# A change to a kernel

A Trainium2 kernel in raw Bass. Each change is traced through the code before it is run; then its result is given, and at the end why.

## The inputs

From the reference program:

~~~python
D_MODEL = 1024
BATCH = 1
SEQ = 512
DEPTH = 1
CHUNK = 64
Q_BLOCK = 128
EPS = 1e-6
NEG_INF = -1e30
MLA_HEADS = 8
MLA_Q_RANK = 384
MLA_KV_RANK = 256
MLA_NOPE_DIM = 64
MLA_ROPE_DIM = 32
MLA_V_DIM = 64
ROPE_BASE = 10000.0
SWA_Q_HEADS = 16
SWA_KV_HEADS = 2
SWA_GROUP = SWA_Q_HEADS // SWA_KV_HEADS
SWA_HEAD_DIM = 64
SWA_WINDOW = 128
SWA_WINDOW_CHUNKS = SWA_WINDOW // CHUNK
REL_BUCKETS = 32
REL_MAX_DIST = 128
D_FF = 2816
N_BRANCHES = 2
IN_SIZES = (MLA_Q_RANK, MLA_KV_RANK, MLA_ROPE_DIM,
            SWA_Q_HEADS * SWA_HEAD_DIM, SWA_KV_HEADS * SWA_HEAD_DIM, SWA_KV_HEADS * SWA_HEAD_DIM)
D_IN = sum(IN_SIZES)
IN_SPLIT_POINTS = tuple(int(s) for s in np.cumsum(IN_SIZES)[:-1])
MLA_OUT = MLA_HEADS * MLA_V_DIM
SWA_OUT = SWA_Q_HEADS * SWA_HEAD_DIM
kernel_name = "chunk_causal_hybrid_mla_swa_block"
_drawn_inputs = setup_inputs
def setup_inputs(seed: int = 0) -> dict:
    key = jax.random.key(seed)
    ks = jax.random.split(key, 24)
    def dense(k, fan_in, fan_out):
        return jax.random.normal(k, (DEPTH, fan_in, fan_out), jnp.float32) * fan_in ** -0.5
    def gain(k, dim):
        return 1.0 + 0.01 * jax.random.normal(k, (DEPTH, dim), jnp.float32)
    return {
        "x": jax.random.normal(ks[0], (BATCH, SEQ, D_MODEL), jnp.float32),
        "ffn1_norm": gain(ks[1], D_MODEL),
        "ffn1_w1": dense(ks[2], D_MODEL, D_FF),
        "ffn1_w3": dense(ks[3], D_MODEL, D_FF),
        "ffn1_w2": dense(ks[4], D_FF, D_MODEL),
        "mix_norm": gain(ks[5], D_MODEL),
        "w_in": dense(ks[6], D_MODEL, D_IN),
        "mla_q_norm": gain(ks[7], MLA_Q_RANK),
        "mla_w_uq": dense(ks[8], MLA_Q_RANK, MLA_HEADS * (MLA_NOPE_DIM + MLA_ROPE_DIM)),
        "mla_kv_norm": gain(ks[9], MLA_KV_RANK),
        "mla_w_ukv": dense(ks[10], MLA_KV_RANK, MLA_HEADS * (MLA_NOPE_DIM + MLA_V_DIM)),
        "rel_table": 0.5 * jax.random.normal(ks[11], (REL_BUCKETS, SWA_Q_HEADS), jnp.float32),
        "swa_sinks": 0.5 * jax.random.normal(ks[12], (DEPTH, SWA_Q_HEADS), jnp.float32),
        "w_gate": dense(ks[13], D_MODEL, N_BRANCHES * D_MODEL),
        "w_o_mla": dense(ks[14], MLA_OUT, D_MODEL),
        "w_o_swa": dense(ks[15], SWA_OUT, D_MODEL),
        "w_out": dense(ks[16], D_MODEL, D_MODEL),
        "ffn2_norm": gain(ks[17], D_MODEL),
        "ffn2_w1": dense(ks[18], D_MODEL, D_FF),
        "ffn2_w3": dense(ks[19], D_MODEL, D_FF),
        "ffn2_w2": dense(ks[20], D_FF, D_MODEL),
        "final_norm": 1.0 + 0.01 * jax.random.normal(ks[21], (D_MODEL,), jnp.float32),
    }
def setup_inputs(seed=0):
    import zlib
    import numpy as np
    out = dict(_drawn_inputs(seed))
    spreads = {}
    factors = {'ffn1_norm': 8.0,
     'mix_norm': 8.0,
     'mla_q_norm': 22.916,
     'mla_kv_norm': 25.453,
     'swa_sinks': 8.0,
     'ffn2_norm': 47.033,
     'final_norm': 30.078,
     'rel_table': 3.924}
    for name, (base, spread) in spreads.items():
        noise = np.random.default_rng([zlib.crc32(name.encode()), seed]).standard_normal(out[name].shape)
        drawn = base * np.exp(spread * noise) if base else spread * noise
        out[name] = __import__('jax').numpy.asarray(drawn.astype(out[name].dtype))
    for name, factor in factors.items():
        out[name] = (out[name] * factor).astype(out[name].dtype)
    return out
~~~

## The kernel

This version passes the check below. Parts that the changes do not touch are left out, as marked.

~~~python
import concourse.bass as bass
from concourse import mybir
from contextlib import ExitStack
import numpy as np
D, S, FF = 1024, 512, 2816
P = 128
KD = D // P
EPS = 1e-6
CHUNK = 64
NC = S // CHUNK
TT = S // P
NEG = -1e30
QR, KVR, ROPE, NOPE, VD = 384, 256, 32, 64, 64
MH = 8
SH, SKV, SD = 16, 2, 64
SG = SH // SKV
BUCKETS, MAX_DIST = 32, 128
BAND = 2 * CHUNK
NDIST = BAND + CHUNK - 1
PARTS = (8, 8, 6)
UNIT = 8 * P
STAGED, SPLIT = 4, 2
U_KS, U_VS, U_QS, U_LAT, U_KPE, U_UK, U_UV, U_UQ, U_GATE, U_OA, U_OB, U_OUT, U_MIX = (
    0, 1, 2, 10, 15, 16, 17, 18, 21, 37, 41, 49, 57)
G_QS, G_LAT, G_SUM, G_SPREAD, G_KPE, G_UK, G_UV, G_UQ, G_GATE, G_OA, G_OB, G_OUT, G_MIX = (
# ... lines 26 to 29 left out
UNITS = FFN2_U + FFN_UNITS
W_STEPS, M_STEPS = NC * 2, MH * TT
STEPS = W_STEPS + M_STEPS
def fillers():
    def halves(kind, t):
        return [(kind, t, 0), (kind, t, 1)]
    pieces = (halves("latent", 0) + halves("latent", 1) + halves("latent", 2) + [("sum", 0, "kv")]
# ... lines 37 to 39 left out
                 ("spread", 0, "q"), ("uv", 0, 0), ("round", 0, "q"), ("uv", 1, 0), ("rest", 0, "q"), ("uv", 2, 0),
                 ("uv", 3, 0), ("uq", 0, 0)])
    later = [("uq", h, 0) for h in range(1, MH)]
# ... lines 43 to 50 stand in the diff
            while at < len(todo) and (spent + cost[todo[at][0]] / 2) * steps < total * (n + 1):
                spent += cost[todo[at][0]]
                plan[-1].append(todo[at])
# ... lines 54 to 77 left out
def trunk_layer(nc, x_t, gains, ffn1_w1, ffn1_w3, ffn1_w2, ffn2_w1, ffn2_w3, ffn2_w2, w_in, w_kpe, w_uk,
# ... lines 79 to 82 left out
    bias_rows = nc.dram_tensor("bias_rows", [SH, CHUNK, NDIST], f32)
    with ExitStack() as ctx:
        def sb(name, shape, dt=f32, scope=ctx):
            return scope.enter_context(nc.sbuf_tensor(name, shape, dt))
        def sem(name):
            return ctx.enter_context(nc.semaphore(name))
# ... lines 89 to 94 left out
        rms = sb("rms", [P, S])
        acc = sb("acc", [P, 2, S])
        sq = sb("sq", [P, 2, S])
        diag = sb("diag", [P, TT, P])
        var, rstd, corr, minus_half = (sb(n, [P, TT]) for n in ("var", "rstd", "corr", "minus_half"))
        gain = sb("gain", [P, 4 * KD + 5, 1])
        idn = sb("idn", [P, P])
        one = sb("one", [P, P])
        rope_sb = sb("rope_sb", [P, S])
        mask_sb = sb("mask_sb", [P, P])
        bias = sb("bias", [P, SG // 2, SKV, BAND])
        sink = sb("sink", [P, 2, 4])
# ... lines 107 to 113 left out
            hot = sb("hot", [BUCKETS, NDIST], f32, ffn)
            rel = sb("rel", [BUCKETS, SH], f32, ffn)
            rel_rows = sb("rel_rows", [SH, NDIST], f32, ffn)
# ... lines 117 to 129 left out
        qs = sb("qs", [P, SG // 2, NC, 2, CHUNK], f32, mix)
        ks = sb("ks", [P, SKV, CHUNK + S], f32, mix)
        vband = sb("vband", [P, NC, P], f32, mix)
# ... lines 133 to 135 left out
        vs_t = probs[:, :, :].rearrange("p a b -> p (a b)")[:, 0:CHUNK + S]
        gsum = probs
        bank = [ctx.enter_context(nc.psum_tensor(f"bank{b}", [P, S], f32)) for b in range(8)]
        O_BANK, S_BANK, T_BANK, RMS_BANK, SUM_BANK = 2, 4, 6, 6, 7
        def filler_bank(r):
            return bank[(3, 0, 1)[(r - G_LAT[0]) % 3]]
        staged_in = [sem(f"staged_in{n}") for n in range(STAGED)]
# ... lines 143 to 150 stand in the diff
        rstd_step, diag_ready = sem("rstd_step"), sem("diag_ready")
        rms_banked, rms_ready = sem("rms_banked"), sem("rms_ready")
        tanh_done, silu_step, h_hi_done, h_ready = sem("tanh_done"), sem("silu_step"), sem("h_hi_done"), sem("h_ready")
        rel_banked, rel_copied, rows_out, bias_in = sem("rel_banked"), sem("rel_copied"), sem("rows_out"), sem("bias_in")
        lat_hi_done, lat_ready = sem("lat_hi_done"), sem("lat_ready")
        kpe_step, kpe_ready, ks_clear = sem("kpe_step"), sem("kpe_ready"), sem("ks_clear")
        vband_banked, vband_ready = sem("vband_banked"), sem("vband_ready")
        q_nope, q_ready = sem("q_nope"), sem("q_ready")
        s_ready, s_step, max_ready, exp_done = sem("s_ready"), sem("s_step"), sem("max_ready"), sem("exp_done")
        den_step, swa_rden = sem("den_step"), sem("swa_rden")
        swa_probs, mla_probs = sem("swa_probs"), sem("mla_probs")
        t_ready, t_read, pv_done, o_read = sem("t_ready"), sem("t_read"), sem("pv_done"), sem("o_read")
        swa_hi_done, swa_ready = sem("swa_hi_done"), sem("swa_ready")
# ... lines 164 to 170 stand in the diff
        norm_width = (D, D, KVR, QR, D, D)
        summed_at = {NORM_X1: (ss_ready, 1), NORM_MIX: (ss_ready, 2), NORM_KV: (grp_ready, MIX_G + G_SUM["kv"] + 1),
                     NORM_Q: (grp_ready, MIX_G + G_SUM["q"] + 1), NORM_X2: (ss_ready, 3), NORM_OUT: (ss_ready, 4)}
# ... lines 174 to 179 stand in the diff
            for i in range(first):
                body(i)
            if n - last - first == 1:
                body(first)
            elif n - last > first:
                with eng.Fori(first, n - last) as i:
                    body(i)
            for i in range(n - last, n):
                body(i)
# ... lines 189 to 191 left out
        def norm_rows(t):
            return slice(t * P, (t + 1) * P)
# ... lines 194 to 201 left out
        def _(sp):
            def load(src, u, i=0):
                wait_past(sp, lo_done, u - STAGED + 1 + 4 * i)
                cols = int(np.prod(src.shape[1:]))
                sp.dma_start(staged[:, u % STAGED, 0:cols], src).then_inc(staged_in[u % STAGED], 16)
            def ffn_loads(ub, w1, w3, w2):
                f0 = 0
                for nf in PARTS:
                    def up(i):
                        for j in range(2):
# ... lines 212 to 220 stand in the diff
                        for j in range(4):
                            load(w2[4 * i + j, :, f0 * P:(f0 + nf) * P], ub + j, i)
# ... lines 223 to 228 stand in the diff
                for pair in range(SG // 2):
                    src = bass.AP(bias_rows, (2 * pair + half) * CHUNK * NDIST + CHUNK - 1,
                                  [[NDIST - 1, CHUNK], [SG * CHUNK * NDIST, SKV], [1, BAND]])
                    sp.dma_start(bias[half * CHUNK:(half + 1) * CHUNK, pair], src).then_inc(bias_in, 16)
# ... lines 233 to 247 left out
                load(w_uq[t], u + U_UQ + t)
            loop(sp, 4, tiles_of(w_gate, U_GATE))
            loop(sp, 1, tiles_of(w_oa, U_OA))
# ... lines 251 to 267 stand in the diff
                pool.memset(acc[:, n % 2, :], 0.0).then_inc(acc_clear, 1)
            def add_square(n, t, i=0):
                s = sq_base[n] + t
                pool.wait_ge(acc_clear, n + 1)
                pool.wait_ge(sq_done, s + 1 + 4 * i)
                wait_past(pool, acc_done, s + 4 * i)
                pool.tensor_tensor(acc[:, n % 2, :], acc[:, n % 2, :], sq[:, s % 2, :], ALU.add)\
                    .then_inc(acc_done, 1)
# ... lines 276 to 282 left out
            def ffn_program(fb, n, of, bring=None):
                root(of)
                for p, nf in enumerate(PARTS):
                    def hidden_lo(i):
                        for j in range(2):
                            pool.wait_ge(h_hi_done, fb + j + 1 + 2 * i)
                            pool.tensor_tensor(h_lo[:, 2 * i + j, :], hid[:, (fb + j) % 2, :],
                                               h_hi[:, 2 * i + j, :].bitcast(f32), ALU.subtract)\
                                .then_inc(h_ready, 1)
                    loop(pool, nf // 2, hidden_lo)
                    fb += nf
# ... lines 294 to 300 stand in the diff
                pool.dma_start(bias_rows.ap(), src).then_inc(rows_out, 16)
            pool.memset(minus_half[:, :], -0.5).then_inc(half_ready, 1)
            clear_acc(NORM_X1)
# ... lines 304 to 306 left out
            pool.wait_ge(grp_ready, MIX_G)
            pool.memset(ks[:, :, :], 0.0).then_inc(ks_clear, 1)
# ... lines 309 to 315 left out
            def normalise(n):
                alone(swa_probs, n + 1)
                pool.wait_ge(swa_rden, n + 1)
                tiles = probs[:, n % 2, :].rearrange("p (t k) -> p t k", t=4)
                pool.tensor_tensor(tiles, tiles, rden[:, n % 2, :].unsqueeze(2).to_broadcast([P, 4, P]), ALU.mult)\
                    .then_inc(swa_probs, 1)
# ... lines 322 to 349 left out
            def summed_lo(i):
                for j in range(4):
                    pool.wait_ge(sum_hi_done, j + 1 + 4 * i)
                    pool.tensor_tensor(summed[:, 4 * i + j, 1, :], gsum[:, j % 2, :],
                                       summed[:, 4 * i + j, 0, :].bitcast(f32), ALU.subtract).then_inc(sum_ready, 1)
            loop(pool, 2, summed_lo)
            clear_acc(NORM_X2)
# ... lines 357 to 362 stand in the diff
            act.dma_start(hot[:, :], onehot).then_inc(rel_in, 16)
            act.dma_start(rel[:, :], rel_table).then_inc(rel_in, 16)
            def split_hi(u, i=0):
                if isinstance(i, int) and u + 4 * i >= UNITS:
                    return
                act.wait_ge(staged_in[u % STAGED], 16 * (u // STAGED + 1) + 16 * i)
                if u >= SPLIT:
                    act.wait_ge(grp_ready, groups_by(u - SPLIT) + 4 * i)
                else:
                    wait_past(act, grp_ready, u - SPLIT + 1 + 4 * i)
                nc.scalar.activation(w_hi[:, u % SPLIT, :], staged[:, u % STAGED, :], ACT.Copy).then_inc(hi_done, 1)
            def square(n, src, t, i=0):
                s = sq_base[n] + t
                nc.scalar.activation(sq[:, s % 2, :], src, ACT.Square).then_inc(sq_done, 1)
            def square_free(n, t, i=0):
                wait_past(act, acc_done, sq_base[n] + t - 1 + 4 * i)
            def scale_hi(layer, t, i=0):
                k = 4 * i + t
                nc.scalar.activation(xg_hi[:, k, :], x[:, k, :], ACT.Copy,
                                     scale=gain[:, layer * KD + k, :]).then_inc(xg_hi_done, 1)
# ... lines 383 to 389 left out
            def down_tiles(u, g, n, layer, i, final=False):
                for j in range(4):
                    split_hi(u + j + SPLIT, i)
                    if n is None:
                        continue
                    square_free(n, j, i)
                    act.wait_ge(grp_read, g + j + 1 + 4 * i)
# ... lines 397 to 402 stand in the diff
                        up_tile(u, g, fb, 0, i)
                        up_tile(u + 2, g + 2, fb + 1, 1, i)
                    if p == 0:
                        split_hi(u + SPLIT)
                        split_hi(u + 1 + SPLIT)
                        act.wait_ge(grp_read, g + 1)
                        nc.scalar.activation(silu[:, 0, :], a_rms[:, 0, :], ACT.Tanh, scale=0.5).then_inc(tanh_done, 1)
# ... lines 410 to 415 left out
                        loop(act, nf // 2, up)
                    u, g, fb = u + 2 * nf, g + 2 * nf, fb + nf
                    end = p == len(PARTS) - 1
# ... lines 419 to 442 stand in the diff
                if n >= 2:
                    act.wait_ge(t_ready, n - 1)
                if n < W_STEPS:
                    nc.scalar.activation(sinkd[:, n % 2, :], sinkd[:, n % 2, :], ACT.Exp)
                    for t in range(4):
                        e = nc.scalar.activation(probs[:, n % 2, t * P:(t + 1) * P], b[:, t * P:(t + 1) * P], ACT.Exp,
                                                 bias=nmax[:, n % 2, t:t + 1], accum_out=den[:, n % 2, t:t + 1])
                    e.then_inc(exp_done, 1)
                else:
                    keys = query_keys(m_step(n)[1])
                    nc.scalar.activation(probs[:, n % 2, 0:keys], b[:, 0:keys], ACT.Exp, bias=nmax[:, n % 2, 0:1],
                                         scale=M_SCALE, accum_out=den[:, n % 2, 0:1]).then_inc(exp_done, 1)
# ... lines 455 to 479 left out
            def filler(kind, t, part):
# ... lines 481 to 507 left out
                            split_hi(u + w + SPLIT)
                elif kind == "gate" and part == 1:
                    split_hi(u + U_GATE + t + SPLIT)
# ... lines 511 to 517 stand in the diff
            for n in range(STEPS):
                if n >= 1:
# ... lines 520 to 537 left out
            def ob_tiles(i):
                for j in range(4):
                    split_hi(u + U_OB + j + SPLIT, i)
                    act.wait_ge(sum_made, j + 1 + 4 * i)
                    nc.scalar.activation(summed[:, 4 * i + j, 0, :], gsum[:, j % 2, :], ACT.Copy)\
                        .then_inc(sum_hi_done, 1)
# ... lines 544 to 549 stand in the diff
                if isinstance(i, int) and u + 4 * i >= UNITS:
                    return
                dve.wait_ge(hi_done, u + 1 + 4 * i)
                nc.vector.tensor_tensor(w_lo[:, u % SPLIT, :], staged[:, u % STAGED, :],
                                        w_hi[:, u % SPLIT, :].bitcast(f32), ALU.subtract).then_inc(lo_done, 1)
# ... lines 555 to 561 left out
            def variance(n, b, signal):
                dve.wait_ge(*summed_at[n])
                nc.vector.tensor_scalar(var[:, :], b[:, 0:TT], 1.0 / norm_width[n], EPS, ALU.mult, ALU.add)\
                    .then_inc(signal, 1)
            def rstd_columns(n):
                step = 3 * n
                def done(ins):
                    nonlocal step
                    ins.then_inc(rstd_step, 1)
# ... lines 571 to 576 stand in the diff
                done(nc.vector.scalar_tensor_tensor(out=rstd[:, :], in0=corr[:, :], scalar=1.5, in1=rstd[:, :],
                                                    op0=ALU.add, op1=ALU.mult))
                nc.vector.tensor_tensor(diag[:, :, :], idn[:, :].unsqueeze(1).to_broadcast([P, TT, P]),
                                        rstd[:, :].unsqueeze(2).to_broadcast([P, TT, P]), ALU.mult)\
                    .then_inc(diag_ready, 1)
            def read_rms(n):
                dve.wait_ge(rms_banked, spread_at[n])
                nc.vector.tensor_copy(rms[:, :], bank[RMS_BANK][:, :]).then_inc(rms_ready, 1)
                dve.wait_ge(rms_ready, spread_at[n])
# ... lines 586 to 593 left out
            def read_b(g, f, j, i):
                dve.wait_ge(grp_ready, g + 1 + 4 * i)
                dve.wait_ge(silu_step, 2 * f + 2 + 4 * i)
                wait_past(dve, h_ready, f - 1 + 2 * i)
                nc.vector.tensor_tensor(hid[:, j, :], bank[g % 4][:, :], silu[:, j, :], ALU.mult).then_inc(grp_read, 1)
            def up_tile(u, g, f, j, i):
                split_lo(u + SPLIT, i)
                read_a(g, f, j, i)
                split_lo(u + 1 + SPLIT, i)
                read_b(g + 1, f, j, i)
# ... lines 604 to 622 stand in the diff
                        read_rms(n)
                        read_a(g, fb, 0, 0)
                        read_b(g + 1, fb, 0, 0)
                        up_tile(u + 2, g + 2, fb + 1, 1, 0)
                        with dve.Fori(1, nf // 2) as i:
                            up(i)
                    else:
                        loop(dve, nf // 2, up)
                    u, g, fb = u + 2 * nf, g + 2 * nf, fb + nf
                    end = p == len(PARTS) - 1
                    loop(dve, 2, lambda i: down_tiles(u, g, 0.25, layer if end else None, i),
                         last=1 if u + KD == UNITS else 0)
                    u, g = u + KD, g + KD
            split_lo(0)
# ... lines 637 to 676 stand in the diff
                def done(ins):
                    ins.then_inc(s_step, 1)
                    steps[0] += 1
                    dve.wait_ge(s_step, steps[0])
# ... lines 681 to 683 left out
                if n < W_STEPS:
                    c, half = n // 2, n % 2
# ... lines 686 to 703 left out
            def normalise(n):
                def done(ins):
                    ins.then_inc(den_step, 1)
                    dsteps[0] += 1
                    dve.wait_ge(den_step, dsteps[0])
                dve.wait_ge(exp_done, n + 1)
                if n < W_STEPS:
                    if n >= 2:
                        dve.wait_ge(swa_probs, n - 1)
                    done(nc.vector.tensor_tensor(den[:, n % 2, :], den[:, n % 2, :], sinkd[:, n % 2, :], ALU.add))
                    nc.vector.reciprocal(rden[:, n % 2, :], den[:, n % 2, :]).then_inc(swa_rden, 1)
                else:
                    keys = query_keys(m_step(n)[1])
                    if n < W_STEPS + 2:
                        dve.wait_ge(swa_probs, n - 1)
                    done(nc.vector.reciprocal(rden[:, n % 2, 0:1], den[:, n % 2, 0:1]))
                    nc.vector.tensor_scalar(probs[:, n % 2, 0:keys], probs[:, n % 2, 0:keys], rden[:, n % 2, 0:1],
                                            None, ALU.mult).then_inc(mla_probs, 1)
# ... lines 722 to 726 left out
            def filler(kind, t, part):
# ... lines 728 to 793 left out
                elif kind == "gate" and part == 1:
                    gg = g + G_GATE + t
                    dve.wait_ge(grp_ready, gg + 1)
                    nc.vector.tensor_tensor(gates[:, t // 2, t % 2, :], filler_bank(G_GATE + t)[:, :], rms[:, :],
# ... lines 798 to 807 stand in the diff
                if n + 2 < STEPS:
                    scores(n + 2)
# ... lines 810 to 827 left out
            def ob_tiles(i):
                for j in range(4):
# ... lines 830 to 833 left out
                    nc.vector.scalar_tensor_tensor(out=gates[:, k, 1, :], in0=gates[:, k, 1, :], scalar=1.0,
                                                   in1=bank[(g + G_OB + j) % 4][:, :], op0=ALU.add, op1=ALU.mult)\
                        .then_inc(grp_read, 1)
                    dve.wait_ge(grp_read, g + G_OB + j + 1 + 4 * i)
                    wait_past(dve, sum_ready, j - 1 + 4 * i)
                    nc.vector.tensor_tensor(gsum[:, j % 2, :], gates[:, k, 0, :], gates[:, k, 1, :], ALU.add)\
                        .then_inc(sum_made, 1)
            loop(dve, 2, ob_tiles, first=1)
            loop(dve, 2, lambda i: down_tiles(u + U_OUT, g + G_OUT, 0.5, 2, i))
# ... lines 843 to 853 stand in the diff
                wh, wl = w_hi[:, u % SPLIT, w_cols], w_lo[:, u % SPLIT, w_cols]
                nc.tensor.matmul(o, wh, hi, start=start, stop=False)
                nc.tensor.matmul(o, wh, lo, start=False, stop=False)
                return nc.tensor.matmul(o, wl, hi, start=False, stop=stop)
            def unit_ready(u, i=0):
                pe.wait_ge(lo_done, u + 1 + 4 * i)
            def bank_free(g, i=0):
                wait_past(pe, grp_read, g - 3 + 4 * i)
                return bank[g % 4]
            def product(u, g, src, nk, i=0, arrive=None):
                unit_ready(u, i)
                o = bank_free(g, i)[:, :]
                for k in range(nk):
                    if arrive:
# ... lines 868 to 900 stand in the diff
                    else:
# ... lines 902 to 916 stand in the diff
                if n < 2:
                    pe.wait_ge(vband_ready, 2)
                    pe.wait_ge(grp_read, g + G_QS + 4 * (n + 1))
                else:
                    pe.wait_ge(exp_done, n - 1)
                if n < W_STEPS:
                    c, half = n // 2, n % 2
                    for j in range(2):
                        pair = 2 * half + j
                        last = nc.tensor.matmul(b[:, j * 2 * BAND:(j + 1) * 2 * BAND],
                                                qs[:, pair, c, :, :].rearrange("p a b -> p (a b)"),
                                                ks[:, :, c * CHUNK:c * CHUNK + BAND], start=True, stop=True)
                    last.then_inc(s_ready, 1)
                else:
                    h, i = m_step(n)
                    if i == 0:
                        pe.wait_ge(q_ready, h + 1)
                        pe.wait_ge(kpe_ready, MH)
# ... lines 935 to 945 stand in the diff
                    pe.wait_ge(rel_copied, 1)
                    for c in range(NC):
                        last = nc.tensor.transpose(bank[S_BANK + c // 4][:, (c % 4) * P:(c % 4 + 1) * P],
                                                   vs_t[:, c * CHUNK:c * CHUNK + BAND], idn[:, :])
# ... lines 950 to 956 stand in the diff
                    pe.wait_ge(swa_probs, n + 1)
                else:
                    pe.wait_ge(mla_probs, n - W_STEPS + 1)
                if n >= 2:
                    pe.wait_ge(t_read, n - 1)
                for t in range(4 if n < W_STEPS else m_step(n)[1] + 1):
                    to = (t % 2) * 2 + t // 2 if n < W_STEPS else t
                    last = nc.tensor.transpose(b[:, to * P:(to + 1) * P], probs[:, n % 2, t * P:(t + 1) * P], idn[:, :])
                last.then_inc(t_ready, 1)
            def swa_values(n):
                half = n % 2
# ... lines 968 to 1004 left out
            def filler(kind, t, part):
# ... lines 1006 to 1023 left out
                elif kind == "uv":
# ... lines 1025 to 1027 left out
                    for k in range(2):
# ... lines 1029 to 1032 left out
                        last = nc.tensor.matmul(o, cl, vh, start=False, stop=k == 1)
                    last.then_inc(grp_ready, 1)
                elif kind == "uq":
                    o = next_bank(G_UQ + t)[:, :]
                    pe.wait_ge(lat_ready, 5)
                    for k in range(3):
                        tile = 3 * t + k
                        unit_ready(u + U_UQ + tile // 8)
# ... lines 1041 to 1047 stand in the diff
                    scores(n + 2)
                transposes(n)
                for piece in PLAN[n + 1]:
# ... lines 1051 to 1058 left out
            for d in range(KD):
# ... lines 1060 to 1064 left out
                for k in range(4):
                    tile = d % 2 * 4 + k
                    last = three(o, slice(tile * P, (tile + 1) * P), uu, om[:, 0, k, :], om[:, 1, k, :], k == 0, k == 3)
                last.then_inc(grp_ready, 1)
            pe.wait_ge(swa_ready, KD)
            def ob_tiles(i):
                for j in range(4):
                    product(u + U_OB + j, g + G_OB + j, from_x, KD, i)
# ... lines 1073 to 1081 stand in the diff
            sum_squares(NORM_OUT)
            spread_rms(NORM_OUT)
def buckets():
    half = BUCKETS // 2
# ... lines 1086 to 1096 left out
    rope = np.concatenate([cos, cos, -sin, sin] * 2).astype(np.float32)
    mask = np.zeros((P, P), np.float32)
    mask[:CHUNK, CHUNK:] = NEG
    return dict(ident=np.eye(P, dtype=np.float32), ones=np.ones((P, P), np.float32), onehot=onehot, rope=rope, mask=mask)
# ... lines 1101 to 1128 left out
    sinks = np.repeat(a["swa_sinks"][0][head], CHUNK, axis=0)
# ... lines 1130 to 1133 left out
    out.update(w_in=tiles(big), w_kpe=kpe.reshape(KD, P, 2 * ROPE).transpose(1, 0, 2).reshape(P, -1),
               w_uk=uk.transpose(1, 0, 2).reshape(P, -1), w_uv=uv.reshape(P, -1), w_uq=uq.reshape(3, P, UNIT),
               w_gate=gate.reshape(16, P, D), w_oa=oa.reshape(4, P, UNIT), w_ob=tiles(ob), w_out=tiles(a["w_out"][0]),
               rel_table=a["rel_table"], sinks=sinks)
# ... lines 1138 to 1153 left out
~~~

## The check

Each version is built for the chip and then run in the instruction-level simulator with its race detector on. The run must end, and the outputs must be finite and agree with the reference within bounds. A version can fail by a data race, a semaphore race, a deadlock, NaN or inf, wrong values, a read of memory that it has not written, or a refusal by the build. The simulator fills memory that was never written with NaN and refuses most reads of bytes that still belong to an earlier tile. The race detector takes semaphore waits and drains, with what follows from them, as order. Queue order serves between TensorE's matmuls and transposes, except in the row-tile case below; on another engine it does not order a compute instruction's write after an earlier compute instruction's read, whatever the distance. It also counts as data races, when nothing orders them, two engines on one PSUM bank and 32-partition quadrant, reads included; two matmuls from different row tiles of one tiling mode into one bank and quadrant; and two Pool instructions in which different Q7 cores both read or both write the same 16 partitions, the cores being counted from each operand's start partition. A wait on an engine's compute instruction covers its earlier compute instructions. Most reads of SBUF or PSUM bytes last written under another tensor's name are refused, padding included.

## Change 1, to the kernel above

~~~diff
--- before.py
+++ after.py
@@ -43,8 +43,8 @@
     for t in range(2 * KD - 1):
         later += halves("gate", t)
     cost = dict(latent=12, kpe=12, sum=2, root=0, spread=4, round=0, rest=0, uk=6, uv=6, uq=9, gate=12)
-    plan = []
-    for todo, steps in ((pieces, W_STEPS - 2), (later, STEPS - W_STEPS + 3)):
+    plan = [pieces[:2]]
+    for todo, steps in ((pieces[2:], W_STEPS - 3), (later, STEPS - W_STEPS + 3)):
         total, spent, at = sum(cost[p[0]] for p in todo), 0, 0
         for n in range(steps):
             plan.append([])
@@ -143,8 +143,8 @@
         hi_done, lo_done = sem("hi_done"), sem("lo_done")
         grp_ready = sem("grp_ready")
         grp_read = sem("grp_read")
-        x_in = [sem(f"x_in{n}") for n in range(KD // 2)]
-        gain_in, const_in, rel_in, half_ready = sem("gain_in"), sem("const_in"), sem("rel_in"), sem("half_ready")
+        x_in = [sem(f"x_in{n}") for n in range(KD)]
+        gain_in, const_in, rel_in, half_ready, table_in = sem("gain_in"), sem("const_in"), sem("rel_in"), sem("half_ready"), sem("table_in")
         xg_hi_done, xg_ready = sem("xg_hi_done"), sem("xg_ready")
         sq_done, acc_done, acc_clear = sem("sq_done"), sem("acc_done"), sem("acc_clear")
         ss_ready, var_ready, root_ready = sem("ss_ready"), sem("var_ready"), sem("root_ready")
@@ -164,7 +164,8 @@
         om_hi_done, om_ready = sem("om_hi_done"), sem("om_ready")
         gate_tanh = sem("gate_tanh")
         sum_made, sum_hi_done, sum_ready = sem("sum_made"), sem("sum_hi_done"), sem("sum_ready")
-        final_made, out_sent = sem("final_made"), sem("out_sent")
+        out_scaled, dve_made, pool_made, out_sent = (
+            sem("out_scaled"), sem("dve_made"), sem("pool_made"), sem("out_sent"))
         NORM_TILES = (KD, KD, KVR // P, QR // P, KD, KD)
         NORM_X1, NORM_MIX, NORM_KV, NORM_Q, NORM_X2, NORM_OUT = range(6)
         sq_base = [sum(NORM_TILES[:n]) for n in range(7)]
@@ -174,6 +175,7 @@
         spread_at = {NORM_X1: 1, NORM_MIX: 2, NORM_X2: 3, NORM_OUT: 4}
         LATENT = {"kv": (NORM_KV, (0, 1)), "q": (NORM_Q, (2, 3, 4))}
         PLAN = fillers()
+        POOL_OUT = (6, 7)
         M_SCALE = float(NOPE + ROPE) ** -0.5
         FFNS = ((0, 0, 0, ffn1_w1, ffn1_w3, ffn1_w2), (FFN2_U, FFN2_G, sum(PARTS), ffn2_w1, ffn2_w3, ffn2_w2))
         def loop(eng, n, body, first=0, last=0):
@@ -212,9 +214,11 @@
                             load(w1[f0 + 2 * i + j], ub + 2 * j, i)
                             load(w3[f0 + 2 * i + j], ub + 2 * j + 1, i)
                             if isinstance(i, int) and ub + i == 0 and j == 0:
-                                for n in range(KD // 2):
-                                    sp.dma_start(x[:, 2 * n:2 * n + 2, :], x_t[:, 2 * n:2 * n + 2, :])\
-                                      .then_inc(x_in[n], 16)
+                                for k in range(1, KD):
+                                    sp.dma_start(x[:, k, :], x_t[:, k, :]).then_inc(x_in[k], 16)
+                                for to, of in ((one, ones), (idn, ident), (rope_sb, rope), (mask_sb, mask),
+                                               (sink, sinks)):
+                                    sp.dma_start(to.ap(), of).then_inc(const_in, 16)
                     loop(sp, nf // 2, up, first=1 if ub == 0 else 0)
                     ub += 2 * nf
                     def down(i):
@@ -223,6 +227,7 @@
                     loop(sp, KD // 4, down)
                     ub += KD
                     f0 += nf
+            sp.dma_start(x[:, 0, :], x_t[:, 0, :]).then_inc(x_in[0], 16)
             ffn_loads(0, ffn1_w1, ffn1_w3, ffn1_w2)
             sp.wait_ge(rows_out, 16)
             for half in range(2):
@@ -251,17 +256,14 @@
             loop(sp, 2, tiles_of(w_ob, U_OB))
             loop(sp, 2, tiles_of(w_out, U_OUT))
             ffn_loads(FFN2_U, ffn2_w1, ffn2_w3, ffn2_w2)
-            for n in range(KD // 2):
-                sp.wait_ge(final_made, 2 * n + 2)
-                sp.dma_start(out[:, 2 * n:2 * n + 2, :], x[:, 2 * n:2 * n + 2, :]).then_inc(out_sent, 16)
-            sp.wait_ge(out_sent, 16 * (KD // 2))
+            sends = ((dve_made, 2, 0, 2), (pool_made, 1, 6, 7), (dve_made, 4, 2, 4), (pool_made, 2, 7, 8),
+                     (dve_made, 5, 4, 5), (dve_made, 6, 5, 6))
+            for made, value, first, end in sends:
+                sp.wait_ge(made, value)
+                sp.dma_start(out[:, first:end, :], x[:, first:end, :]).then_inc(out_sent, 16)
+            sp.wait_ge(out_sent, 16 * len(sends))
         @block.gpsimd
         def _(pool):
-            pool.dma_start(idn[:, :], ident).then_inc(const_in, 16)
-            pool.dma_start(one[:, :], ones).then_inc(const_in, 16)
-            pool.dma_start(rope_sb[:, :], rope).then_inc(const_in, 16)
-            pool.dma_start(mask_sb[:, :], mask).then_inc(const_in, 16)
-            pool.dma_start(sink[:, :, :], sinks).then_inc(const_in, 16)
             def clear_acc(n):
                 if n >= 2:
                     pool.wait_ge(*summed_at[n - 2])
@@ -294,7 +296,11 @@
                     if p == 0 and bring:
                         bring()
                 clear_acc(n)
-                loop(pool, 2, lambda i: [add_square(n, t, i) for t in range(4)], first=1)
+                if n == NORM_OUT:
+                    for t in range(KD - 1):
+                        add_square(n, t)
+                else:
+                    loop(pool, 2, lambda i: [add_square(n, t, i) for t in range(4)], first=1)
             def send_bias_rows():
                 pool.wait_ge(rel_copied, 1)
                 src = rel_rows[:, :].unsqueeze(1).to_broadcast([SH, CHUNK, NDIST])
@@ -357,6 +363,10 @@
             loop(pool, 2, lambda i: [add_square(NORM_X2, t, i) for t in range(4)], first=1)
             ffn_program(sum(PARTS), NORM_OUT, NORM_X2)
             root(NORM_OUT)
+            pool.wait_ge(out_scaled, KD)
+            pool.wait_ge(rms_ready, spread_at[NORM_OUT])
+            for k in POOL_OUT:
+                pool.tensor_tensor(x[:, k, :], x[:, k, :], rms[:, :], ALU.mult).then_inc(pool_made, 1)
         @block.scalar
         def _(act):
             act.dma_start(gain[:, :, 0], gains).then_inc(gain_in, 16)
@@ -397,6 +407,10 @@
                     if layer is not None:
                         scale_hi(layer, j, i)
                     square(n, x[:, 4 * i + j, :], j, i)
+                    if n == NORM_OUT:
+                        k = 4 * i + j
+                        nc.scalar.activation(x[:, k, :], x[:, k, :], ACT.Copy, scale=gain[:, 3 * KD + k, :])\
+                            .then_inc(out_scaled, 1)
             def ffn_program(u, g, fb, n, layer):
                 for p, nf in enumerate(PARTS):
                     def up(i):
@@ -419,24 +433,23 @@
                     loop(act, 2, lambda i: down_tiles(u, g, n if end else None, layer, i),
                          last=1 if u + KD == UNITS else 0)
                     u, g = u + KD, g + KD
+            act.wait_ge(half_ready, 1)
+            nc.scalar.activation(corr[:, :], minus_half[:, :], ACT.Copy).then_inc(table_in, 1)
             split_hi(0)
             act.wait_ge(gain_in, 16)
             for k in range(KD):
-                act.wait_ge(x_in[k // 2], 16)
+                act.wait_ge(x_in[k], 16)
                 scale_hi(0, k)
+                if k == 2:
+                    split_hi(1)
+                if k >= 2:
+                    square_free(NORM_X1, k - 2)
+                    square(NORM_X1, x[:, k - 2, :], k - 2)
+            for k in (KD - 2, KD - 1):
                 square_free(NORM_X1, k)
                 square(NORM_X1, x[:, k, :], k)
-                if k == 3:
-                    split_hi(1)
             ffn_program(0, 0, 0, NORM_MIX, 1)
             u, g = MIX_U, MIX_G
-            for w in range(U_LAT):
-                split_hi(u + w + SPLIT)
-                if w == 4:
-                    act.wait_ge(vband_banked, 1)
-                    for half in range(2):
-                        nc.scalar.activation(vband[:, 4 * half:4 * half + 4, :].rearrange("p a b -> p (a b)"),
-                                             bank[S_BANK + half][:, :], ACT.Copy).then_inc(vband_ready, 1)
             def exponentials(n):
                 b = bank[S_BANK + n % 2]
                 act.wait_ge(max_ready, n + 1)
@@ -511,7 +524,15 @@
                     act.wait_ge(grp_read, g + G_GATE + t + 1)
                     nc.scalar.activation(gates[:, t // 2, t % 2, :], gates[:, t // 2, t % 2, :], ACT.Tanh,
                                          scale=0.5).then_inc(gate_tanh, 1)
-            exponentials(0)
+            for w in range(U_LAT):
+                if w == U_LAT - 1:
+                    exponentials(0)
+                split_hi(u + w + SPLIT)
+                if w == 4:
+                    act.wait_ge(vband_banked, 1)
+                    for half in range(2):
+                        nc.scalar.activation(vband[:, 4 * half:4 * half + 4, :].rearrange("p a b -> p (a b)"),
+                                             bank[S_BANK + half][:, :], ACT.Copy).then_inc(vband_ready, 1)
             exponentials(1)
             for piece in PLAN[0]:
                 filler(*piece)
@@ -544,6 +565,8 @@
             loop(act, 2, ob_tiles)
             loop(act, 2, lambda i: down_tiles(u + U_OUT, g + G_OUT, NORM_X2, 2, i))
             ffn_program(FFN2_U, FFN2_G, sum(PARTS), NORM_OUT, None)
+            act.wait_ge(rms_banked, spread_at[NORM_OUT])
+            nc.scalar.activation(rms[:, :], bank[RMS_BANK][:, :], ACT.Copy).then_inc(rms_ready, 1)
         @block.vector
         def _(dve):
             def split_lo(u, i=0):
@@ -571,6 +594,8 @@
                     step += 1
                     dve.wait_ge(rstd_step, step)
                 dve.wait_ge(root_ready, n + 1)
+                if n == 0:
+                    dve.wait_ge(table_in, 1)
                 done(nc.vector.tensor_tensor(corr[:, :], rstd[:, :], rstd[:, :], ALU.mult))
                 done(nc.vector.scalar_tensor_tensor(out=corr[:, :], in0=corr[:, :], scalar=-0.5, in1=var[:, :],
                                                     op0=ALU.mult, op1=ALU.mult))
@@ -604,19 +629,21 @@
             def down_tiles(u, g, factor, layer, i):
                 for j in range(4):
                     k = 4 * i + j
-                    split_lo(u + j + SPLIT, i)
                     dve.wait_ge(grp_ready, g + j + 1 + 4 * i)
                     nc.vector.scalar_tensor_tensor(out=x[:, k, :], in0=bank[(g + j) % 4][:, :], scalar=factor,
                                                    in1=x[:, k, :], op0=ALU.mult, op1=ALU.add).then_inc(grp_read, 1)
+                    split_lo(u + j + SPLIT, i)
                     if layer is not None:
                         scale_lo(layer, j, i)
-            def ffn_program(u, g, fb, layer, n):
+            def ffn_program(u, g, fb, layer, n, bring=None):
                 for p, nf in enumerate(PARTS):
                     def up(i):
                         up_tile(u, g, fb, 0, i)
                         up_tile(u + 2, g + 2, fb + 1, 1, i)
                     if p == 0:
                         split_lo(u + SPLIT)
+                        if bring:
+                            bring()
                         variance(n, bank[SUM_BANK], var_ready)
                         rstd_columns(n)
                         split_lo(u + 1 + SPLIT)
@@ -637,40 +664,14 @@
             dve.wait_ge(gain_in, 16)
             for k in range(KD):
                 scale_lo(0, k)
-                if k == 3:
+                if k == 2:
                     split_lo(1)
-            dve.wait_ge(rel_banked, 1)
-            nc.vector.tensor_copy(rel_rows[:, :], bank[S_BANK][0:SH, 0:NDIST]).then_inc(rel_copied, 1)
-            dve.wait_ge(const_in, 16 * 5)
-            ffn_program(0, 0, 0, 1, NORM_X1)
+            def relative_bias():
+                dve.wait_ge(rel_banked, 1)
+                nc.vector.tensor_copy(rel_rows[:, :], bank[S_BANK][0:SH, 0:NDIST]).then_inc(rel_copied, 1)
+                dve.wait_ge(const_in, 16 * 5)
+            ffn_program(0, 0, 0, 1, NORM_X1, relative_bias)
             u, g = MIX_U, MIX_G
-            for w in range(U_LAT):
-                if w == 0:
-                    split_lo(u + SPLIT)
-                    variance(NORM_MIX, bank[SUM_BANK], var_ready)
-                    rstd_columns(NORM_MIX)
-                if w == 1:
-                    split_lo(u + 1 + SPLIT)
-                    read_rms(NORM_MIX)
-                    b = bank[(g + U_KS) % 4]
-                    dve.wait_ge(ks_clear, 1)
-                    for h in range(SKV):
-                        rows = slice(h * SD, (h + 1) * SD)
-                        e = nc.vector.tensor_tensor(ks[rows, h, CHUNK:CHUNK + S], b[rows, :], rms[rows, :], ALU.mult)
-                    e.then_inc(grp_read, 1)
-                    dve.wait_ge(grp_ready, g + U_VS + 1)
-                    nc.vector.memset(vs_t[:, 0:CHUNK], 0.0)
-                    nc.vector.tensor_tensor(vs_t[:, CHUNK:CHUNK + S], bank[(g + U_VS) % 4][:, :], rms[:, :], ALU.mult)\
-                        .then_inc(grp_read, 1)
-                if w >= U_QS:
-                    dve.wait_ge(grp_ready, g + w + 1)
-                    t = w - U_QS
-                    nc.vector.scalar_tensor_tensor(out=qs[:, t // 2, :, t % 2, :],
-                                                   in0=bank[(g + w) % 4][:, :].rearrange("p (c q) -> p c q", c=NC),
-                                                   scalar=float(SD) ** -0.5,
-                                                   in1=rms[:, :].rearrange("p (c q) -> p c q", c=NC),
-                                                   op0=ALU.mult, op1=ALU.mult).then_inc(grp_read, 1)
-                    split_lo(u + w + SPLIT)
             steps = [0]
             def scores(n):
                 b = bank[S_BANK + n % 2]
@@ -798,10 +799,38 @@
                                             ALU.mult)\
                         .then_inc(grp_read, 1)
                     split_lo(u + U_GATE + t + SPLIT)
-            dve.wait_ge(bias_in, 16 * SG)
-            scores(0)
+            for w in range(U_LAT):
+                if w == 0:
+                    split_lo(u + SPLIT)
+                    variance(NORM_MIX, bank[SUM_BANK], var_ready)
+                    rstd_columns(NORM_MIX)
+                if w == 1:
+                    split_lo(u + 1 + SPLIT)
+                    read_rms(NORM_MIX)
+                    b = bank[(g + U_KS) % 4]
+                    dve.wait_ge(ks_clear, 1)
+                    for h in range(SKV):
+                        rows = slice(h * SD, (h + 1) * SD)
+                        e = nc.vector.tensor_tensor(ks[rows, h, CHUNK:CHUNK + S], b[rows, :], rms[rows, :], ALU.mult)
+                    e.then_inc(grp_read, 1)
+                    dve.wait_ge(grp_ready, g + U_VS + 1)
+                    nc.vector.memset(vs_t[:, 0:CHUNK], 0.0)
+                    nc.vector.tensor_tensor(vs_t[:, CHUNK:CHUNK + S], bank[(g + U_VS) % 4][:, :], rms[:, :], ALU.mult)\
+                        .then_inc(grp_read, 1)
+                if w == U_LAT - 1:
+                    dve.wait_ge(bias_in, 16 * SG)
+                    scores(0)
+                if w >= U_QS:
+                    dve.wait_ge(grp_ready, g + w + 1)
+                    t = w - U_QS
+                    nc.vector.scalar_tensor_tensor(out=qs[:, t // 2, :, t % 2, :],
+                                                   in0=bank[(g + w) % 4][:, :].rearrange("p (c q) -> p c q", c=NC),
+                                                   scalar=float(SD) ** -0.5,
+                                                   in1=rms[:, :].rearrange("p (c q) -> p c q", c=NC),
+                                                   op0=ALU.mult, op1=ALU.mult).then_inc(grp_read, 1)
+                    split_lo(u + w + SPLIT)
+            normalise(0)
             scores(1)
-            normalise(0)
             for piece in PLAN[0]:
                 filler(*piece)
             for n in range(STEPS):
@@ -843,11 +872,10 @@
             ffn_program(FFN2_U, FFN2_G, sum(PARTS), None, NORM_X2)
             variance(NORM_OUT, bank[SUM_BANK], var_ready)
             rstd_columns(NORM_OUT)
-            dve.wait_ge(rms_banked, spread_at[NORM_OUT])
-            for k in range(KD):
-                nc.vector.scalar_tensor_tensor(out=x[:, k, :], in0=x[:, k, :], scalar=gain[:, 3 * KD + k, :],
-                                               in1=bank[RMS_BANK][:, :], op0=ALU.mult, op1=ALU.mult)\
-                    .then_inc(final_made, 1)
+            dve.wait_ge(rms_ready, spread_at[NORM_OUT])
+            dve.wait_ge(out_scaled, KD)
+            for k in range(KD - len(POOL_OUT)):
+                nc.vector.tensor_tensor(x[:, k, :], x[:, k, :], rms[:, :], ALU.mult).then_inc(dve_made, 1)
         @block.tensor
         def _(pe):
             def three(o, w_cols, u, hi, lo, start, stop):
@@ -868,33 +896,52 @@
                         pe.wait_ge(arrive[0], arrive[1] + k + 1)
                     last = three(o, slice(k * P, (k + 1) * P), u, *src(k), k == 0, k == nk - 1)
                 last.then_inc(grp_ready, 1)
+            def pair_product(u, g, src, nk, i=0, arrive=None):
+                for half in range(2):
+                    for j in range(2):
+                        if half == 0:
+                            unit_ready(u + j, i)
+                            bank_free(g + j, i)
+                        for k in range(half * nk // 2, (half + 1) * nk // 2):
+                            if arrive and j == 0:
+                                pe.wait_ge(arrive[0], arrive[1] + k + 1)
+                            last = three(bank[(g + j) % 4][:, :], slice(k * P, (k + 1) * P), u + j, *src(k),
+                                         k == 0, k == nk - 1)
+                        if half == 1:
+                            last.then_inc(grp_ready, 1)
             def from_x(k):
                 return xg_hi[:, k, :], xg_lo[:, k, :]
             def from_hidden(k):
                 return h_hi[:, k, :], h_lo[:, k, :]
             def sum_squares(n, b=None, signal=None):
                 b, signal = (bank[SUM_BANK], ss_ready) if b is None else (b, signal)
-                pe.wait_ge(acc_done, sq_base[n + 1])
+                pe.wait_ge(acc_done, sq_base[n + 1] - (n == NORM_OUT))
+                if n == NORM_OUT:
+                    pe.wait_ge(sq_done, sq_base[n + 1])
                 for t in range(TT):
                     last = nc.tensor.matmul(b[:, t:t + 1], acc[:, n % 2, norm_rows(t)], one[:, 0:1],
-                                            start=True, stop=True)
+                                            start=True, stop=n != NORM_OUT)
+                    if n == NORM_OUT:
+                        last = nc.tensor.matmul(b[:, t:t + 1], sq[:, (sq_base[n + 1] - 1) % 2, norm_rows(t)],
+                                                one[:, 0:1], start=False, stop=True)
                 last.then_inc(signal, 1)
             def spread_rms(n, b=None, signal=None):
                 b, signal = (bank[RMS_BANK], rms_banked) if b is None else (b, signal)
                 pe.wait_ge(diag_ready, n + 1)
                 nc.tensor.matmul(b[:, :], one[:, :], diag[:, :, :].rearrange("p a b -> p (a b)"),
                                  start=True, stop=True).then_inc(signal, 1)
-            def ffn_program(u, g, fb, layer, n):
+            def ffn_program(u, g, fb, layer, n, bring=None):
                 for p, nf in enumerate(PARTS):
                     def up(i):
                         for j in range(4):
                             product(u + j, g + j, from_x, KD, i)
                     if p == 0:
-                        product(u, g, from_x, KD, arrive=(xg_ready, KD * layer))
+                        pair_product(u, g, from_x, KD, arrive=(xg_ready, KD * layer))
+                        if bring:
+                            bring()
                         sum_squares(n)
-                        product(u + 1, g + 1, from_x, KD)
+                        product(u + 2, g + 2, from_x, KD)
                         spread_rms(n)
-                        product(u + 2, g + 2, from_x, KD)
                         product(u + 3, g + 3, from_x, KD)
                         with pe.Fori(1, nf // 2) as i:
                             up(i)
@@ -902,15 +949,17 @@
                         loop(pe, nf // 2, up)
                     u, g = u + 2 * nf, g + 2 * nf
                     def down(i):
-                        for j in range(4):
-                            product(u + j, g + j, from_hidden, nf, i, arrive=(h_ready, fb) if j == 0 else None)
+                        pair_product(u, g, from_hidden, nf, i, arrive=(h_ready, fb))
+                        for j in (2, 3):
+                            product(u + j, g + j, from_hidden, nf, i)
                     loop(pe, KD // 4, down)
                     u, g, fb = u + KD, g + KD, fb + nf
-            pe.wait_ge(rel_in, 32)
-            nc.tensor.matmul(bank[S_BANK][0:SH, 0:NDIST], rel[:, :], hot[:, :], start=True, stop=True)\
-                .then_inc(rel_banked, 1)
-            pe.wait_ge(const_in, 16 * 5)
-            ffn_program(0, 0, 0, 0, NORM_X1)
+            def relative_bias():
+                pe.wait_ge(rel_in, 32)
+                nc.tensor.matmul(bank[S_BANK][0:SH, 0:NDIST], rel[:, :], hot[:, :], start=True, stop=True)\
+                    .then_inc(rel_banked, 1)
+                pe.wait_ge(const_in, 16 * 5)
+            ffn_program(0, 0, 0, 0, NORM_X1, relative_bias)
             u, g = MIX_U, MIX_G
             def scores(n):
                 b = bank[S_BANK + n % 2]
@@ -935,11 +984,11 @@
                     rows = slice(0, NOPE + ROPE)
                     nc.tensor.matmul(b[:, 0:query_keys(i)], qm[rows, h, norm_rows(i)], km[rows, h, 0:query_keys(i)],
                                      start=True, stop=True).then_inc(s_ready, 1)
-            for w in range(U_LAT):
-                product(u + w, g + w, from_x, KD, arrive=(xg_ready, KD) if w == 0 else None)
-                if w == 0:
-                    sum_squares(NORM_MIX)
-                if w == 1:
+            pair_product(u, g, from_x, KD, arrive=(xg_ready, KD))
+            sum_squares(NORM_MIX)
+            for w in range(U_QS, U_LAT):
+                product(u + w, g + w, from_x, KD)
+                if w == U_QS:
                     spread_rms(NORM_MIX)
                 if w == 3:
                     pe.wait_ge(grp_read, g + U_VS + 1)
@@ -950,7 +999,6 @@
                     last.then_inc(vband_banked, 1)
                 if w == U_LAT - 2:
                     scores(0)
-            scores(1)
             def transposes(n):
                 b = bank[T_BANK + n % 2]
                 if n < W_STEPS:
@@ -1041,7 +1089,9 @@
                         last = three(o, slice((tile % 8) * P, (tile % 8 + 1) * P), u + U_UQ + tile // 8,
                                      *latent(2 + k), k == 0, k == 2)
                     last.then_inc(grp_ready, 1)
-            for piece in PLAN[0]:
+            filler(*PLAN[0][0])
+            scores(1)
+            for piece in PLAN[0][1:]:
                 filler(*piece)
             for n in range(STEPS):
                 if n + 2 < STEPS:
@@ -1073,9 +1123,9 @@
             def from_sum(k):
                 return summed[:, k, 0, :], summed[:, k, 1, :]
             def out_tiles(i):
-                for j in range(4):
-                    product(u + U_OUT + j, g + G_OUT + j, from_sum, KD, i,
-                            arrive=(sum_ready, 0) if j == 0 else None)
+                pair_product(u + U_OUT, g + G_OUT, from_sum, KD, i, arrive=(sum_ready, 0))
+                for j in (2, 3):
+                    product(u + U_OUT + j, g + G_OUT + j, from_sum, KD, i)
             loop(pe, 2, ob_tiles)
             loop(pe, 2, out_tiles)
             ffn_program(FFN2_U, FFN2_G, sum(PARTS), 2, NORM_X2)
~~~

### Trace

1. Hunks in order.
- `fillers`: `PLAN[0]` becomes `pieces[:2]`, and the following step count falls to `W_STEPS - 3`.
- Semaphores: eight `x_in`; new `table_in`, `out_scaled`, `dve_made`, `pool_made`; `POOL_OUT = (6, 7)`.
- SP: x goes tile by tile, constants move from Pool to SP, six output sends.
- Pool: the NORM_OUT square sum drops its last tile; Pool multiplies x tiles 6 and 7.
- ACT: `down_tiles` scales x by the gain in place for NORM_OUT; early `corr` copy; squares lag by two; the `U_LAT` loop moves; ACT copies `rms` at the end.
- DVE: `split_lo` moves after the read in `down_tiles`; `relative_bias` moves into `ffn_program`; the `U_LAT` loop moves; the final multiply is shared.
- PE: `pair_product`, the last square added in `sum_squares`, `scores(1)` later.

2. Plan length. The old count is 1 * (`W_STEPS - 2`) + (`STEPS - W_STEPS + 3`) = STEPS + 1 lists. The new one is 1 + (`W_STEPS - 3`) + (`STEPS - W_STEPS + 3`) = STEPS + 1. `PLAN[n + 1]` still reaches its last entry, and all four engines, Pool, ACT, DVE and PE, read the same list.

3. SP at the start. Tile 0 of x is sent first, then units 0 and 1, then x tiles 1 to 7, then five constants raising `const_in` to 80. No wait precedes these, since `load` waits only from u = 4. DVE and PE both wait `16 * 5`. Counts agree.

4. Early ACT work. `corr` is written by ACT after `half_ready` and DVE waits `table_in` before its first write of `corr`, so those two writes are ordered. For x, k = 0 and 1 scale only; k = 2 scales, runs `split_hi(1)` and squares tile 0; k = 7 squares tile 5; the tail squares 6 and 7. That makes eight squares. DVE reaches `split_lo(1)` after three `scale_lo`, which need `xg_hi_done` from k = 0 to 2 only. No cycle.

5. `pair_product` with nk = 8: half 0 puts k = 0..3 of unit u in bank g % 4, then k = 0..3 of unit u+1 in bank (g+1) % 4; half 1 does k = 4..7, and each group increments `grp_ready` at its end in the order g, g+1. With nk = 6 the halves are 0..2 and 3..5. The groups sit in different banks, so neither start flag clears the other's bits, which the Trainium skill's PSUM page confines to one bank and its quadrants. Does the pair need a unit not yet split? Units u and u+1 are split by the two-unit lookahead, and u+2 only after group g. In DVE `down_tiles`, trip j = 0 waits group g, then does `split_lo(u+2)`; PE's third product needs exactly that. In the first FFN, DVE does `split_lo(2)` once ACT has seen group 0, then waits `rel_banked`, which PE issues after both groups. Closed.

6. The mix start. PE runs `scores(0)` after w = 8; DVE runs its `scores(0)` at w = 9, before group 9's read. PE's product 9 needs unit 9, split on DVE at w = 7. ACT's `exponentials(0)` at w = 9 needs `max_ready` 1, which DVE gives first. ACT has waited `vband_banked` at w = 4, so writing `probs` cannot overtake the transposes of `vs_t`. PE's first latent piece needs unit 10, split at w = 8; parts of `filler` are left out. The printed lines show no cycle.

7. ACT at the end, in `down_tiles` with n == NORM_OUT. `loop(act, 2, ..., last=1)` runs body(0) and body(1) with integers. For i = 0, j = 0 the queue holds:
`square_free(n, j, i)`, `act.wait_ge(grp_read, g + j + 1 + 4 * i)`,
`square(n, x[:, 4 * i + j, :], j, i)`, which reads `x[:, 0, :]` and writes `sq`, incrementing `sq_done`;
then `nc.scalar.activation(x[:, k, :], x[:, k, :], ACT.Copy, scale=...)`, which writes `x[:, 0, :]`.
What orders the second's write after the first's read? `scale_hi` is not between, and it would not be a wait. ACT executes no wait on `sq_done` here.

8. Could an earlier wait cover it? `square_free` for tile t waits `acc_done` at `sq_base[n] + t - 1`, which concerns squares at least two back, and it precedes the present square. A middle trip, i = 0, j = 3: the wait covers squares up to tile 1, and the square of x tile 3 is followed directly by the copy into x tile 3. The last, i = 1, j = 3: tile 7, the same. The increments `sq_done` and `out_scaled` inform others, not ACT itself. The check says queue order on engines other than TensorE does not order a write after an earlier read, whatever the distance. All eight tiles therefore have an unordered read and write. The copy's own in-place read against its own write is within one instruction and is not at issue. Finding: a data race on x on ACT.

9. The rest of the tail. `sum_squares(NORM_OUT)` waits `acc_done` at the base less one, matching Pool's seven adds, and `sq_done` at the full count; slot `(sq_base[6] - 1) % 2` is not rewritten. Each column t gets start, then an add to the same column, before the next start clears bits; the sum survives. `rms_ready` reaches 3 from DVE and 4 from ACT. DVE and Pool both wait `out_scaled` at KD and `rms_ready` at 4, and take tiles 0..5 and 6..7. The Pool multiply has SBUF operands only. Sends: 0..1 at `dve_made` 2, tile 6 at `pool_made` 1, 2..3 at 4, tile 7 at 2, then 4 and 5. All eight covered, and values would be right.

10. Weighing. Lookahead, bank and semaphore counts close. The gain copy straight after the square on ACT lacks any wait, on every schedule, for all eight tiles, and no printed line closes it. The forecast is a data race reported on x in the last FFN's down tiles, with no earlier fault found.

Verdict before the run: it fails with a data race (chance of passing: 10 in 100).

### Result

The version passed the check.

## Why change 1 passed

A near version failed with a data race:

~~~text
PsumBankConflict: PSUM bank conflict (core 0): DVE READ(bank6) and the earlier Activation READ(bank6) both use PSUM bank 6, partitions 0-31, and nothing orders them: the earlier instruction is Activation instruction #593 and engine DVE is only synchronized with Activation instructions through #592.
Prior Instruction I-2970 : ACT Activation wait:S[rms_banked]>=4 out=[dt.float32@rms_set:[[512, 128], [1, 512]]] in=[dt.float32@bank6_set:[[512, 128], [1, 512]], 0, 1, 0] func=ActivationFunctionType.Copy  update:S[rms_ready]++1
[cut]
~~~

From that version to this one:

~~~diff
--- before.py
+++ after.py
@@ -873,8 +873,8 @@
             variance(NORM_OUT, bank[SUM_BANK], var_ready)
             rstd_columns(NORM_OUT)
-            dve.wait_ge(rms_banked, spread_at[NORM_OUT])
+            dve.wait_ge(rms_ready, spread_at[NORM_OUT])
             dve.wait_ge(out_scaled, KD)
             for k in range(KD - len(POOL_OUT)):
-                nc.vector.tensor_tensor(x[:, k, :], x[:, k, :], bank[RMS_BANK][:, :], ALU.mult).then_inc(dve_made, 1)
+                nc.vector.tensor_tensor(x[:, k, :], x[:, k, :], rms[:, :], ALU.mult).then_inc(dve_made, 1)
         @block.tensor
         def _(pe):
~~~

The place the near version broke is the final read of bank 6. ACT now copies it, `nc.scalar.activation(rms[:, :], bank[RMS_BANK][:, :], ACT.Copy).then_inc(rms_ready, 1)`. DVE stays off it by multiplying by `rms`, and `dve.wait_ge(rms_ready, spread_at[NORM_OUT])`, value 4, puts that multiply after the copy. Before the change only DVE read the bank there, so `rms_banked` was enough.

In the near version DVE waited `rms_banked` 4, as ACT did, and read `bank[RMS_BANK]`. `dve.wait_ge(out_scaled, KD)` reaches only the eighth gain copy. That copy stands just before the rms copy on ACT, so it is evidently #592 and the rms copy #593, as the message says. Two reads by different engines on one bank and 32-partition quadrant count as a conflict when nothing orders them. The rule is in the check and the message, and the Trainium skill's PSUM page says such colliding reads raise a hardware error on trn2.

`sum_squares(NORM_OUT)` also holds: Pool adds seven tiles, and the eighth comes straight from `sq` after `sq_done`.

The ACT `square` that reads `x` and the gain copy that then overwrites it have no printed wait between them. The run reported no race there. Why the checker accepts the pair is not shown; the skill calls the ScalarE queue strict FIFO but states no rule for this case.

The trace in hindsight. Step 8 went wrong in its finding: "a data race on x on ACT". Its reading of the lines is right: no wait stands between `square(n, x[:, 4 * i + j, :], j, i)` and the in-place Copy. It took the check's sentence on a write after an earlier read as certain to be reported for this pair, on one engine over the same tile in the same order. The run reported nothing. No printed line supplies an order, so only the checker's actual handling of such a pair could have shown this; why it accepts it remains open. The chip is not settled by the pass.

Step 9 listed `rms_ready` at 4 for DVE and Pool, but treated it only as the readiness of `rms`. It never asked who else reads bank 6. The ACT copy beside the removed DVE operand `bank[RMS_BANK][:, :]` shows that DVE now leaves the bank to ACT at the tail, and that a DVE read of it would have needed to be ordered with ACT's read, as by this same wait. Step 10 is right that no wait stands there, but it repeats step 8's error in its forecast of "a data race reported on x", which the run refutes.

To carry over. When a change gives one 32-partition quadrant of a PSUM bank a second reading engine, check that the two reads are ordered, as by a wait on the first read's completion, or that the other engine reads the SBUF copy after it, and not merely that it waits on the matmul that filled the bank.
